# A change to a kernel

A Trainium2 kernel in Tile for eight cores. Each change is traced through the code before it is run; then its result is given, and at the end why.

## The inputs

From the reference program:

~~~python
D_MODEL = 1024
BATCH = 1
SEQ = 2048
DEPTH = 1
PLE_DIM = 256
RWKV_HEADS = 8
RWKV_HEAD_DIM = 64
RWKV_WIDTH = RWKV_HEADS * RWKV_HEAD_DIM
DECAY_LORA = 64
AAA_LORA = 64
MV_LORA = 32
GATE_LORA = 128
LNX_EPS = 64e-5
SWA_Q_HEADS = 8
SWA_KV_HEADS = 2
SWA_HEAD_DIM = 64
SWA_GROUP = SWA_Q_HEADS // SWA_KV_HEADS
SWA_WIDTH = SWA_Q_HEADS * SWA_HEAD_DIM
SWA_KV_WIDTH = SWA_KV_HEADS * SWA_HEAD_DIM
WINDOW = 128
BLOCK = 128
ATTN_SCALE = 1.0 / math.sqrt(SWA_HEAD_DIM)
REL_BUCKETS = 32
REL_MAX_DIST = 128
MIX_WIDTH = RWKV_WIDTH + SWA_WIDTH
D_FF = 4 * D_MODEL
NORM_EPS = 1e-6
RWKV_COLS = 3 * RWKV_WIDTH + DECAY_LORA + AAA_LORA + GATE_LORA
SWA_COLS = SWA_WIDTH + 2 * SWA_KV_WIDTH
IN_COLS = RWKV_COLS + SWA_COLS
kernel_name = "hymba_rwkv7_swa_sink_hybrid"
_drawn_inputs = setup_float32
def setup_float32(seed: int = 0) -> dict:
    key = jax.random.key(0)
    ks = iter(jax.random.split(key, 40))
    f32 = jnp.float32
    def nrm(shape, scale):
        return jax.random.normal(next(ks), shape, f32) * scale
    def gain(shape):
        return 1.0 + nrm(shape, 0.05)
    L, Lm1 = DEPTH, DEPTH - 1
    return {
        "x": nrm((BATCH, SEQ, D_MODEL), 1.0),
        "p": nrm((DEPTH, BATCH, SEQ, PLE_DIM), 1.0),
        "norm_mix_g": gain((L, D_MODEL)),
        "w_in": nrm((L, D_MODEL, IN_COLS), D_MODEL ** -0.5),
        "mu_shift": jax.random.uniform(next(ks), (L, RWKV_COLS), f32),
        "w0": jax.random.uniform(next(ks), (L, RWKV_WIDTH), f32, -5.0, 0.0),
        "w_up": nrm((L, DECAY_LORA, RWKV_WIDTH), 0.1),
        "a0": nrm((L, RWKV_WIDTH), 0.1),
        "a_up": nrm((L, AAA_LORA, RWKV_WIDTH), 0.5 * AAA_LORA ** -0.5),
        "g_up": nrm((L, GATE_LORA, RWKV_WIDTH), GATE_LORA ** -0.5),
        "vres_down": nrm((Lm1, D_MODEL, MV_LORA), D_MODEL ** -0.5),
        "mu_vres": jax.random.uniform(next(ks), (Lm1, MV_LORA), f32),
        "v0": 1.0 + nrm((Lm1, RWKV_WIDTH), 0.1),
        "vres_up": nrm((Lm1, MV_LORA, RWKV_WIDTH), 0.5 * MV_LORA ** -0.5),
        "k_k": 0.85 + nrm((L, RWKV_WIDTH), 0.05),
        "k_a": 1.0 + nrm((L, RWKV_WIDTH), 0.05),
        "r_k": nrm((L, RWKV_HEADS, RWKV_HEAD_DIM), 0.1),
        "lnx_g": gain((L, RWKV_WIDTH)),
        "lnx_b": nrm((L, RWKV_WIDTH), 0.01),
        "sinks": nrm((L, SWA_Q_HEADS), 1.0),
        "rel_bias": nrm((REL_BUCKETS, SWA_Q_HEADS), 0.5),
        "w_out": nrm((L, MIX_WIDTH, D_MODEL), MIX_WIDTH ** -0.5),
        "norm_mlp_g": gain((L, D_MODEL)),
        "w_ff_up": nrm((L, D_MODEL, D_FF), D_MODEL ** -0.5),
        "w_ff_down": nrm((L, D_FF, D_MODEL), D_FF ** -0.5),
        "ple_proj": nrm((L, PLE_DIM, D_MODEL), PLE_DIM ** -0.5),
        "ple_norm_g": gain((L, D_MODEL)),
        "ple_gate": nrm((L, D_MODEL, D_MODEL), D_MODEL ** -0.5),
        "final_norm_g": gain((D_MODEL,)),
    }
def setup_float32(seed=0):
    import zlib
    import numpy as np
    out = dict(_drawn_inputs(seed))
    spreads = {}
    factors = {'w_up': 3.183,
     'a0': 3.799,
     'k_k': 14.715,
     'k_a': 2.73,
     'lnx_g': 3.455,
     'lnx_b': 30.276,
     'sinks': 8.0,
     'ple_norm_g': 3.36,
     'rel_bias': 3.228}
    for name, (base, spread) in spreads.items():
        noise = np.random.default_rng([zlib.crc32(name.encode()), seed]).standard_normal(out[name].shape)
        drawn = base * np.exp(spread * noise) if base else spread * noise
        out[name] = __import__('jax').numpy.asarray(drawn.astype(out[name].dtype))
    for name, factor in factors.items():
        out[name] = (out[name] * factor).astype(out[name].dtype)
    return out
def setup_inputs():
    return {k: jnp.asarray(v).astype(jnp.bfloat16) for k, v in setup_float32(0).items()}
~~~

## The kernel

This version passes the check below. Parts that the changes do not touch are left out, as marked.

~~~python
import math
from contextlib import ExitStack
import ml_dtypes
import numpy as np
import concourse.bass as bass
from concourse import mybir
from concourse.libnrt import PhysicalAddress, get_dma_mask_from_physical, logical_to_physical_core_id
F32 = mybir.dt.float32
BF = mybir.dt.bfloat16
ACT = mybir.ActivationFunctionType
OP = mybir.AluOpType
AX = mybir.AxisListType
# ... lines 13 to 54 left out
def kernel(tc, ins, outs):
# ... lines 56 to 62 left out
    V, S, G, PE = nc.vector, nc.scalar, nc.gpsimd, nc.tensor
    def dbg(name, ap):
        if DBG is not None:
            d = nc.dram_tensor("dbg_" + name, list(ap.shape), ap.dtype, kind="Internal")
            nc.sync.dma_start(out=d[tuple(slice(None) for _ in ap.shape)], in_=ap)
            DBG.append("dbg_" + name)
    with (
        tc.sbuf_pool(name="keep", bufs=1) as kp,
# ... lines 71 to 73 left out
    ):
# ... lines 75 to 81 left out
        rp = rwx.enter_context(tc.sbuf_pool(name="rw", bufs=1))
# ... lines 83 to 87 left out
        xin = kp.tile([128, 2, 1024], BF, name="xin")
        W = rp.tile([128, 2, 4, 4, 128], BF, name="W")
        BK = rp.tile([128, 4, 4, 2, 64], BF, name="BK")
        AR = rp.tile([128, 4, 4, 2, 64], BF, name="AR")
        xh = W[:, 0, 0:2].rearrange("p a c t -> p (a c t)")
        xd = ins["x"][0]
        cb = kp.tile([128, 1280], BF, name="cb")
        ident, center, ones = cb[:, 0:128], cb[:, 128:256], cb[:, 256:384]
        mmk, ndk, adk, aok, scanm, flip = cb[:, 384:512], cb[:, 512:640], cb[:, 640:768], cb[:, 768:896], cb[:, 896:1152], cb[:, 1152:1280]
        flag = kp.tile([128, 10], F32, name="flag")
        pr = kp.tile([58, 128], BF, name="pr")
# ... lines 99 to 104 left out
        def row(eng, nm):
            src = ins[nm][0]
# ... lines 107 to 112 left out
        wcol = {}
        win_d = ins["w_in"][0].rearrange("(k p) c -> p k c", p=128)
        def load_win(gi):
            c = order[gi]
            t = wtiles[gi // 2][:, :, (gi % 2) * 256 : (gi % 2) * 256 + 256]
            nc.sync.dma_start(out=t, in_=win_d[:, :, c : c + 256])
            for half in range(2):
                wcol[c + 128 * half] = t[:, :, half * 128 : half * 128 + 128]
        lw = rp.tile([128, 2, 512], BF, name="lw")
        V.memset(lw[:], 0.0)
        gup = rp.tile([128, 512], BF, name="gup")
        hot = rp.tile([33, 768], BF, name="hot")
        rb = rp.tile([33, 8], BF, name="rb")
        snk = rp.tile([128, 8], BF, name="snk")
# ... lines 127 to 133 stand in the diff
        nc.sync.dma_start(out=xh, in_=xd[bass.ds((pid * 256 + 1920) % 2048, 128), :])
        S.dma_start(out=cb[:], in_=big_d[:, :])
        row(S, "norm_mix_g")
        row(S, "mu_shift")
        row(S, "w0")
        nc.sync.dma_start(out=flag[:], in_=flag_d[bass.ds(pid, 1), :].to_broadcast([128, 10]))
        row(G, "a0")
        row(G, "k_k")
        row(G, "k_a")
        row(G, "r_k")
        load_win(0)
        load_win(1)
        row(nc.sync, "lnx_g")
        row(nc.sync, "lnx_b")
        row(nc.sync, "norm_mlp_g")
        load_win(2)
        nc.sync.dma_start(out=lw[0:64, 0], in_=ins["w_up"][0])
        nc.sync.dma_start(out=lw[64:128, 1], in_=ins["a_up"][0])
        nc.sync.dma_start(out=gup[:], in_=ins["g_up"][0])
# ... lines 153 to 156 left out
        nc.sync.dma_start(out=rb[0:32, :], in_=ins["rel_bias"][:, :])
        nc.sync.dma_start(out=snk[:], in_=ins["sinks"][0:1, :].to_broadcast([128, 8]))
        nc.sync.dma_start(out=pin[:], in_=ins["p"][0, 0][bass.ds(pid * 256, 256), :].rearrange("(t p) f -> p t f", p=128))
        nc.sync.dma_start(out=wple[:], in_=ins["ple_proj"][0].rearrange("(k p) f -> p k f", p=128))
        nc.sync.dma_start(out=gple[:], in_=ins["ple_norm_g"][0:1, :].to_broadcast([128, 1024]))
        nc.sync.dma_start(out=gfin[:], in_=ins["final_norm_g"][:].unsqueeze(0).to_broadcast([128, 1024]))
# ... lines 163 to 166 left out
        wout_d = ins["w_out"][0].rearrange("(k p) f -> p k f", p=128)
        wup_d = ins["w_ff_up"][0].rearrange("(k p) f -> p k f", p=128)
        wdn_d = ins["w_ff_down"][0].rearrange("(k p) f -> p k f", p=128)
        wg_d = ins["ple_gate"][0].rearrange("(k p) f -> p k f", p=128)
        wout = [stream(wp, "w8k", wout_d, False, i, 5) for i in range(2)]
        wup = [stream(wp, "w8k", wup_d, False, i, 5) for i in range(3)]
        prm = kp.tile([128, 58], F32, name="prm")
        pb = bank("prb", BF, tag="sol")
        PE.transpose(pb[:, 0:58], pr[:], ident[0:58, 0:58])
        V.tensor_copy(out=prm[:], in_=pb[:, 0:58])
        nhalf = kp.tile([128, 8], F32, name="nhalf")
        V.memset(nhalf[:], -0.5)
        I32 = mybir.dt.int32
        def rstd(out, in_, eps, scale=1.0):
            n = out.free_size() if hasattr(out, "free_size") else int(np.prod(out.shape[1:]))
            nw = kp.tile([128, 3, 16], F32, name="nw", bufs=3)
# ... lines 183 to 186 left out
            for it in range(NEWTON):
                V.scalar_tensor_tensor(out=t, in0=y, scalar=-0.5, in1=y, op0=OP.mult, op1=OP.mult)
                V.tensor_mul(out=t, in0=t, in1=x)
                if it == NEWTON - 1 and scale != 1.0:
                    V.tensor_scalar(out=t, in0=t, scalar1=1.5, scalar2=scale, op0=OP.add, op1=OP.mult)
# ... lines 192 to 194 left out
        epsc = kp.tile([128, 2], F32, name="epsc")
        V.memset(epsc[:, 0:1], 64e-5)
        V.memset(epsc[:, 1:2], 1e-6)
        def rstda(out, in_, bias):
            S.activation(out=out, in_=in_, func=ACT.Ln, bias=bias)
            S.activation(out=out, in_=out, func=ACT.Exp, scale=-0.5)
# ... lines 201 to 205 left out
        prx = kp.tile([128, 40], F32, name="prx")
        o1 = off["mu_shift"]
        V.tensor_scalar(out=prx[:, 0:14], in0=prm[:, o1 : o1 + 14], scalar1=-1.0, scalar2=1.0, op0=OP.mult, op1=OP.add)
        o1 = off["w0"]
        V.tensor_scalar(out=prx[:, 14:22], in0=prm[:, o1 : o1 + 8], scalar1=0.5, scalar2=None, op0=OP.mult)
        o1 = off["k_a"]
        V.tensor_scalar(out=prx[:, 22:26], in0=prm[:, o1 : o1 + 4], scalar1=0.5, scalar2=None, op0=OP.mult)
        V.tensor_scalar(out=prx[:, 26:30], in0=prm[:, o1 : o1 + 4], scalar1=-0.5, scalar2=1.0, op0=OP.mult, op1=OP.add)
        rkm = rp.tile([128, 4, 128], BF, name="rkm")
        for j in range(4):
            V.tensor_scalar(out=rkm[:, j], in0=ones, scalar1=par("r_k", j), scalar2=None, op0=OP.mult)
        if True:
            ss = kp.tile([128, 3], F32, name="ss")
            rs = kp.tile([128, 3], F32, name="rs")
# ... lines 220 to 222 left out
            for t in (1, 2, 0):
# ... lines 224 to 226 left out
                else:
                    S.activation(out=junk, in_=xs[t], func=ACT.Square, scale=1.0 / 32.0, accum_out=ss[:, t : t + 1])
# ... lines 229 to 233 left out
            hT = rp.tile([128, 8, 384], BF, name="hT")
            for k in range(8):
                b = bank("hTb", tag=("sol", "swa")[k % 2])
                for t in (1, 2, 0):
                    PE.matmul(b[:, t * 128 : t * 128 + 128], lhsT=xs[t][:, k * 128 : k * 128 + 128], rhs=dg[:, t], start=True, stop=True, skip_group_check=True)
# ... lines 239 to 242 left out
            def proj(blk, out):
# ... lines 244 to 249 left out
                V.scalar_tensor_tensor(out=out, in0=b[:, 1:257], scalar=prx[:, blk : blk + 1], in1=m[:], op0=OP.mult, op1=OP.add)
            xwa = rp.tile([128, 256], BF, name="xwa")
            xg = rp.tile([128, 256], BF, name="xg")
            proj(12, xwa[:])
            S.activation(out=xwa[0:64, :], in_=xwa[0:64, :], func=ACT.Tanh)
            proj(13, xg[:])
            S.activation(out=xg[:], in_=xg[:], func=ACT.Tanh, scale=0.5)
            V.tensor_scalar(out=xg[:], in0=xg[:], scalar1=0.5, scalar2=0.5, op0=OP.mult, op1=OP.add)
            vT = rp.tile([128, 4, 256], BF, name="vT")
            Pend = rp.tile([128, 4, 4], F32, name="Pend")
            E = rp.tile([128, 4, 256], BF, name="E")
            Fb = rp.tile([128, 4, 256], BF, name="Fb")
            GT = rp.tile([128, 4, 4, 64], BF, name="GT")
            BKT = rp.tile([128, 4, 4, 128], BF, name="BKT")
            UV = rp.tile([128, 2, 4, 4, 64], BF, name="UV")
            Rf = rp.tile([128, 4, 4, 64], BF, name="Rf")
            idp = rp.tile([128, 4, 4, 64], BF, name="idp")
            Rg = rp.tile([128, 4, 256], BF, name="Rg")
            Z = rp.tile([128, 5, 4, 128], BF, name="Z")
            XK = rp.tile([128, 4, 4, 128], BF, name="XK")
            zero = rp.tile([128, 512], BF, name="zero")
            V.memset(zero[:], 0.0)
            V.memset(UV[:], 0.0)
            V.memset(Z[:, 0], 0.0)
            id4 = ident.unsqueeze(1).to_broadcast([128, 4, 128])
            idr = rp.tile([128, 4, 64], BF, name="idr")
            for h in range(2):
                q = slice(h * 64, h * 64 + 64)
                G.tensor_copy(out=idr[q], in_=ident[q, q].unsqueeze(1).to_broadcast([64, 4, 64]))
                G.tensor_copy(out=Z[q, 0, :, 64:128], in_=idr[q])
# ... lines 280 to 289 left out
            def m4(out, lhsT, rhs, start=True, stop=True):
                for c in range(4):
                    PE.matmul(out[:, c * 128 : c * 128 + 128], lhsT=lhsT[:, c], rhs=rhs[:, c], start=start, stop=stop, skip_group_check=True)
# ... lines 293 to 295 left out
            def evict(out, in_):
# ... lines 297 to 299 left out
                else:
                    S.copy(out=out, in_=in_)
            tags = dict(AD="t1", A4="t1", ET="t1", N2="t3", X0="t3", X3="t3", A2="t4", X1="t4", AO="t6", X2="t6")
# ... lines 303 to 307 left out
            def step(j, name, lhsT, rhs, add=None, out=None):
# ... lines 309 to 316 left out
                else:
                    if add is not None:
                        PE.matmul(b[:], lhsT=ident, rhs=add.rearrange("p j t -> p (j t)"), start=True, stop=False, skip_group_check=True)
                    m4(b, lhsT, rhs, start=add is None)
                    S.copy(out=t, in_=v4(b))
                return t
            def cstep(j, name, lhsT, rhs, add=None, block=None):
                b = bank(name + "_b", tag=("sol", "prep")[j % 2])
                fold = add is not None and j % 2 == 1
                if fold:
                    PE.matmul(b[:, 0:256], lhsT=ident, rhs=add.rearrange("p j t -> p (j t)"), start=True, stop=False, skip_group_check=True)
                for c in range(4):
                    PE.matmul(b[:, c * 64 : c * 64 + 64], lhsT=lhsT[:, c], rhs=rhs[:, c], start=not fold, stop=True, skip_group_check=True)
                b4 = b[:, 0:256].rearrange("p (j t) -> p j t", j=4)
                t = None if block is not None else sp.tile([128, 4, 64], BF, name=name, tag="c" + name, bufs=4)[:]
                for q in half if block is not None else [slice(0, 128)]:
                    dst = block[q, :, q] if block is not None else t
                    if j % 2:
                        S.copy(out=dst, in_=b4[q])
# ... lines 336 to 340 left out
            half = [slice(0, 64), slice(64, 128)]
            def prep_a(j):
                def tt(name, dt=BF):
                    return sp.tile([128, 256], dt, name=name, bufs=2)
                rT, kT, taT, Pc, Pi, kn, k2, tmp, tmp2 = (tt(n) for n in ("rT", "kT", "taT", "Pc", "Pi", "kn", "k2", "tmp", "tmp2"))
                sq = k2
                th, L = tt("th", F32), tt("L", F32)
                Pp = PPt[j % 2]
                proj(j, rT[:])
                proj(4 + j, kT[:])
                proj(8 + j, vT[:, j])
                bw = bank("lw_b")
                PE.matmul(bw[:, 0:256], lhsT=lw[:, 0, j * 128 : j * 128 + 128], rhs=xwa[:], start=True, stop=True)
# ... lines 354 to 360 stand in the diff
                S.activation(out=Pc[:], in_=L[:], func=ACT.Exp)
                S.activation(out=Pi[:], in_=L[:], func=ACT.Exp, scale=-1.0)
                S.activation(out=ch(Pp[:])[:, :, 1:64], in_=ch(L[:])[:, :, 0:63], func=ACT.Exp)
                S.activation(out=Pend[:, j], in_=ch(L[:])[:, :, 63], func=ACT.Exp)
                S.activation(out=sq[:], in_=kT[:], func=ACT.Square, scale=par("k_k", j))
                bs = bank("ss_b")
                rf = sp.tile([128, 4], F32, name="rnf", bufs=2)
                rnb = sp.tile([128, 4], BF, name="rnb", bufs=2)
                for tb in range(2):
                    PE.matmul(bs[:, tb * 2 : tb * 2 + 2], lhsT=sq[:, tb * 128 : tb * 128 + 128], rhs=ones[:, 0:128:64], start=True, stop=True, skip_group_check=True)
                V.tensor_scalar(out=rf[:], in0=bs[:, 0:4], scalar1=1e-24, scalar2=None, op0=OP.max)
                G.tensor_tensor(out=rnb[:], in0=rf[:], in1=nhalf[:, 0:4], op=OP.pow)
                rn2 = sp.tile([128, 4, 64], BF, name="rn2", bufs=2)
                G.tensor_copy(out=rn2[:], in_=rnb[:].unsqueeze(2).to_broadcast([128, 4, 64]))
                S.activation(out=tmp[:], in_=taT[:], func=ACT.Identity, scale=prx[:, 22 + j : 23 + j], bias=prx[:, 26 + j : 27 + j])
                V.tensor_scalar(out=tmp2[:], in0=taT[:], scalar1=-0.5, scalar2=-0.5, op0=OP.mult, op1=OP.add)
                return rT, kT, Pc, Pi, kn, k2, tmp, tmp2, rn2, Pp
            def prep_b(j, st):
# ... lines 379 to 381 left out
                for tb in range(2):
                    PE.matmul(bn[:, tb * 128 : tb * 128 + 128], lhsT=rn2[:, tb * 2 : tb * 2 + 2].rearrange("p a t -> p (a t)"), rhs=ident, start=True, stop=True, skip_group_check=True)
# ... lines 384 to 388 left out
                for h in range(2):
                    q = half[h]
# ... lines 391 to 400 left out
            def front(j):
                ND, AB = NDt[j], ABt[j]
                bm = [bank("mm_b", tag="sol") for h in range(2)]
                for c in range(4):
                    for h in range(2):
                        q = half[h]
# ... lines 407 to 410 left out
                ba = [bank("a_b", tag="sol") for h in range(2)]
                for c in range(4):
                    for h in range(2):
                        q = half[h]
                        PE.matmul(ba[h][q, c * 64 : c * 64 + 64], lhsT=AR[q, j, c, 0, :], rhs=BK[q, j, c, h, :], start=True, stop=True)
                D1 = sp.tile([128, 4, 64], BF, name="D1", bufs=4)
                for h in range(2):
                    q = half[h]
# ... lines 419 to 421 left out
                    S.copy(out=AB[q, :, q], in_=ba[h][q, 0:256].rearrange("p (j t) -> p j t", j=4))
                bv = bank("v_b", tag="sol")
                for c in range(4):
                    for h in range(2):
                        PE.matmul(bv[half[1 - h], c * 64 : c * 64 + 64], lhsT=vT[:, j, c * 64 : c * 64 + 64], rhs=center[:, half[h]], start=True, stop=True, skip_group_check=True)
                for h in range(2):
                    q = half[1 - h]
                    S.copy(out=UV[q, h, j], in_=bv[q, 0:256].rearrange("p (j t) -> p j t", j=4))
# ... lines 430 to 432 left out
                S.copy(out=BKT[:, j], in_=bt[:, 0:512].rearrange("p (j t) -> p j t", j=4))
# ... lines 434 to 437 left out
            def x0(j, m):
                bx = bank("x0_b", tag=("sol", "prep")[j % 2])
                for c in range(4):
                    for h in range(2):
                        q = half[h]
                        PE.matmul(bx[q, c * 128 : c * 128 + 64], lhsT=AR[:, j, c, 0, :], rhs=ident[:, q], start=True, stop=True, skip_group_check=True)
                        PE.matmul(bx[q, c * 128 + 64 : c * 128 + 128], lhsT=W[:, h, j, c, 0:64], rhs=UV[:, h, j, c, :], start=True, stop=True, skip_group_check=True)
                m["X0"] = sol("X0")[:]
                (S.copy if j % 2 else V.tensor_copy)(out=m["X0"], in_=v4(bx))
# ... lines 447 to 452 left out
            def back(j):
                for h in range(2):
                    q = half[h]
# ... lines 456 to 458 left out
                for h in range(2):
                    q = half[h]
                    PE.matmul(bg[h][q, 0:256], lhsT=ident[q, q], rhs=idp[q, j].rearrange("p j t -> p (j t)"), start=True, stop=False, skip_group_check=True)
                for c in range(4):
                    for h in range(2):
                        q = half[h]
                        PE.matmul(bg[h][q, c * 64 : c * 64 + 64], lhsT=XK[q, j, c, 0:64], rhs=BKT[q, j, c, q], start=False, stop=True, skip_group_check=True)
                for h in range(2):
                    q = half[h]
                    PE.matmul(br[h][q, 0:256], lhsT=ident[q, q], rhs=AR[q, j, :, 1, :], start=True, stop=False, skip_group_check=True)
                for c in range(4):
                    for h in range(2):
                        q = half[h]
                        last = PE.matmul(br[h][q, c * 64 : c * 64 + 64], lhsT=XK[q, j, c, 0:64], rhs=W[q, h, j, c, 64:128], start=False, stop=True, skip_group_check=True)
                for h in range(2):
                    q = half[h]
                    evict(GT[q, j], bg[h][q, 0:256].rearrange("p (j t) -> p j t", j=4))
                    evict(Rf[q, j], br[h][q, 0:256].rearrange("p (j t) -> p j t", j=4))
                return last
            wv8 = rp.tile([8, 768], BF, name="wv8")
            for i in range(2):
                b = bank("rel_b", tag="swa")
                PE.matmul(b[0:8, 0:384], lhsT=rb[:], rhs=hot[:, i * 384 : i * 384 + 384], start=True, stop=True)
                V.tensor_copy(out=wv8[:, i * 384 : i * 384 + 384], in_=b[0:8, 0:384])
            G.dma_start(out=wd[:, :], in_=wv8[:])
            biasN = rp.tile([128, 8, 256], BF, name="biasN")
            biasT = rp.tile([128, 2, 8, 128], BF, name="biasT")
            G.dma_start(out=biasN[:], in_=bass.AP(wd, 384, [[1, 128], [768, 8], [1, 256]]))
            for kb in range(2):
                G.dma_start(out=biasT[:, kb], in_=bass.AP(wd, 129 - 128 * kb, [[1, 128], [768, 8], [1, 128]]))
            biasP = rp.tile([128, 8, 128], BF, name="biasP")
# ... lines 490 to 495 stand in the diff
                    st[j] = prep_a(j)
                elif job[0] == "B":
# ... lines 498 to 503 stand in the diff
                    if nm == "X0":
                        x0(j, m)
                    elif nm == "X4":
                        step(j, nm, m[lt], m[rh], add=m[add], out=XK[:, j])
                    elif nm in ("D2", "D3", "Yd", "D4"):
                        m[nm] = cstep(j, nm, m[lt], m[rh], add=m[add] if add else None, block=D4t[j] if nm == "D4" else None)
                    else:
                        m[nm] = step(j, nm, m[lt], m[rh], add=m[add] if add else None)
            for j in range(4):
                last = back(j)
            qT = rp.tile([128, 4, 256], BF, name="qT")
            for j in range(4):
                b = bank("q_b", tag="swa")
# ... lines 517 to 520 left out
            kTT = rp.tile([128, 2, 384], BF, name="kTT")
# ... lines 522 to 525 left out
            S.copy(out=kTT[:, 0], in_=b[:, 0:384])
            for h in range(2):
                G.dma_start(out=kTT[half[h], 1], in_=kTT[half[1 - h], 0])
            va = rp.tile([128, 3, 2, 66], BF, name="va")
# ... lines 530 to 534 left out
            S.copy(out=va[:, :, :, 0:64], in_=b[:, 0:384].rearrange("p (t g d) -> p t g d", t=3, g=2))
# ... lines 536 to 540 left out
            nmx = rp.tile([128, 2, 2, 4], BF, name="nmx")
            nsk = rp.tile([128, 2, 4], BF, name="nsk")
            esk = rp.tile([128, 2, 2, 4], F32, name="esk")
            swT = kp.tile([128, 4, 256], BF, name="swT")
# ... lines 545 to 547 left out
            def local_states():
                for c2 in range(2):
                    b = bank("lz_b", tag="sol")
                    for i in range(2):
                        for j in range(4):
                            for h in range(2):
                                q = half[h]
                                col = i * 256 + j * 64
                                PE.matmul(b[q, col : col + 64], lhsT=BKT[:, j, c2 * 2 + i, q], rhs=UV[:, h, j, c2 * 2 + i, :], start=True, stop=True, skip_group_check=True)
                    evict(LZ[:, c2 * 2 : c2 * 2 + 2], b[:].rearrange("p (c j t) -> p c j t", c=2, j=4))
            def chain(c):
                bz = [bank("z_b", tag="sol") for h in range(2)]
                for j in range(4):
                    for h in range(2):
                        q = half[h]
                        if c < 3:
                            PE.matmul(bz[h][q, j * 128 : j * 128 + 128], lhsT=GT[q, j, c, :], rhs=Z[q, c, j, :], start=(j == 0), stop=False, skip_group_check=True)
                        else:
                            PE.matmul(bz[h][q, j * 128 : j * 128 + 64], lhsT=GT[q, j, c, :], rhs=Z[q, c, j, 0:64], start=(j == 0), stop=False, skip_group_check=True)
                            PE.matmul(bz[h][q, j * 128 + 64 : j * 128 + 128], lhsT=Z[q, c, j, 64:128], rhs=GT[q, j, c, :], start=False, stop=False, skip_group_check=True)
                for h in range(2):
                    q = half[h]
                    PE.matmul(bz[h][q, :].rearrange("p (j t) -> p j t", j=4)[:, :, 0:64], lhsT=ident[q, q], rhs=LZ[q, c], start=False, stop=True, skip_group_check=True)
                for h in range(2):
                    q = half[h]
                    dst = snd[q] if c == 3 else Z[q, c + 1]
                    last = (V.tensor_copy if c == 3 and h == 0 else S.copy)(out=dst, in_=bz[h][q, :].rearrange("p (j t) -> p j t", j=4))
                return last
            def logits(tb, jj):
                bs = [bank("lg_b", tag=("swa", "prep")[jj]) for h in range(2)]
                for h in range(2):
                    hs = slice(h + 4 * jj, h + 4 * jj + 3, 2)
                    b3 = bs[h][:].rearrange("p (j t) -> p j t", j=2)
                    if tb == 0:
                        PE.matmul(b3[:, :, 0:128], lhsT=flip, rhs=biasP[:, hs, :], start=True, stop=False, skip_group_check=True)
                        PE.matmul(b3[:, :, 128:256], lhsT=flip, rhs=biasN[:, hs, 128:256], start=False, stop=False, skip_group_check=True)
                    else:
                        PE.matmul(bs[h][:], lhsT=flip, rhs=biasN[:, hs, :], start=True, stop=False, skip_group_check=True)
                for i in range(2):
                    for h in range(2):
                        q = half[h]
                        j = jj * 2 + i
                        PE.matmul(bs[h][:, i * 256 : i * 256 + 256], lhsT=qT[q, j, tb * 128 : tb * 128 + 128], rhs=kTT[q, (j // 2) ^ h, tb * 128 : tb * 128 + 256], start=False, stop=True, skip_group_check=True)
                for h in range(2):
                    V.tensor_reduce(out=nmx[:, tb, h, jj * 2 : jj * 2 + 2], in_=bs[h][:].rearrange("p (j t) -> p j t", j=2), axis=AX.X, op=OP.max, negate=True)
                if jj == 1:
                    V.tensor_tensor(out=nmx[:, tb], in0=nmx[:, tb], in1=nsk[:], op=OP.min)
                    V.tensor_sub(out=esk[:, tb], in0=nmx[:, tb], in1=nsk[:])
# ... lines 596 to 602 stand in the diff
                t0 = (tb + kb) * 128
                for h in hs:
                    PE.matmul(bs[h][:], lhsT=flip, rhs=biasT[:, kb, h:8:2, :], start=True, stop=False, skip_group_check=True)
                    for j in range(4):
                        PE.matmul(bs[h][:, j * 128 : j * 128 + 128], lhsT=nmx[:, tb, h, j : j + 1].to_broadcast([128, 128]), rhs=ident, start=False, stop=False, skip_group_check=True)
                for j in range(4):
                    for h in hs:
                        q = half[h]
                        PE.matmul(bs[h][:, j * 128 : j * 128 + 128], lhsT=kTT[q, (j // 2) ^ h, t0 : t0 + 128], rhs=qT[q, j, tb * 128 : tb * 128 + 128], start=False, stop=True, skip_group_check=True)
                for h in hs:
                    S.activation(out=PT[:, kb, h], in_=bs[h][:], func=ACT.Exp, bias=flag[:, 1:2] if (tb == 0 and kb == 0) else 0.0)
            sos = {}
            def pv(tb):
                PT = PTs[tb]
                so = sos[tb] = xp.tile([128, 4, 2, 64], BF, name="so", bufs=2)
                for h in range(2):
                    b = bank("pv_b", tag="swa")
                    for j in range(4):
                        for kb in range(2):
                            PE.matmul(b[:, j * 66 : j * 66 + 65], lhsT=PT[:, kb, h, j * 128 : j * 128 + 128], rhs=va[:, tb + kb, j // 2, 0:65], start=(kb == 0), stop=(kb == 1))
# ... lines 623 to 627 left out
            def swt(tb):
                b = bank("swt_b", BF, tag="swa")
                for j in range(4):
                    PE.transpose(b[:, j * 128 : j * 128 + 128], sos[tb][:, j].rearrange("p h d -> p (h d)"), ident)
                S.copy(out=swT[:, :, tb * 128 : tb * 128 + 128], in_=b[:, 0:512].rearrange("p (j t) -> p j t", j=4))
            Y = []
            def local_outputs(h):
                Y.append(bank(("yE", "yO")[h], tag="prep"))
                PE.matmul(Y[h][:], lhsT=zero[:, 0:128], rhs=zero[:], start=True, stop=False, skip_group_check=True)
                for c in range(4):
                    t0 = (c % 2) * 64
                    for j in range(4):
                        col = (c // 2) * 256 + j * 64
                        PE.matmul(Y[h][t0 : t0 + 64, col : col + 64], lhsT=W[:, h, j, c, 64:128], rhs=UV[:, h, j, c, :], start=False, stop=False, skip_group_check=True)
            def state_outputs(c):
                t0 = (c % 2) * 64
                for j in range(4):
                    for h in range(2):
                        q = half[h]
                        col = (c // 2) * 256 + j * 64
# ... lines 648 to 660 stand in the diff
                    PE.matmul(pq[h][q, 0:256], lhsT=ident[q, q], rhs=allz[q, r, :, 0:64], start=True, stop=False, skip_group_check=True)
                for j in range(4):
                    for h in range(2):
                        q = half[h]
                        rhs = Sp[q, r, j, :] if r > 1 else allz[q, 0, j, 0:64]
                        PE.matmul(pq[h][q, j * 64 : j * 64 + 64], lhsT=allz[q, r, j, 64:128], rhs=rhs, start=False, stop=True, skip_group_check=True)
                for h in range(2):
                    q = half[h]
                    (S.copy if h else V.tensor_copy)(out=Sp[q, r + 1], in_=pq[h][q, 0:256].rearrange("p (j t) -> p j t", j=4))
                if r == 1:
                    G.tensor_scalar(out=S0[:], in0=allz[:, 0, :, 0:64], scalar1=flag[:, 3:4], scalar2=None, op0=OP.mult)
                if r < 5:
                    pick = xp.tile([128, 4, 64], BF, name="pick", bufs=2)
                    G.tensor_scalar(out=pick[:], in0=Sp[:, r + 1], scalar1=flag[:, 3 + r : 4 + r], scalar2=None, op0=OP.mult)
                    G.tensor_add(out=S0[:], in0=S0[:], in1=pick[:])
                else:
                    V.scalar_tensor_tensor(out=S0[:], in0=Sp[:, r + 1], scalar=flag[:, 3 + r : 4 + r], in1=S0[:], op0=OP.mult, op1=OP.add)
            def carried_outputs():
                for tb in range(2):
                    for j in range(4):
                        for h in range(2):
                            q = half[h]
                            col = tb * 256 + j * 64
                            if tb:
                                PE.matmul(Y[h][:, col : col + 64], lhsT=Rg[q, j, 128:256], rhs=S0[q, j, :], start=False, stop=True, skip_group_check=True)
                            else:
                                PE.matmul(Y[h][0:64, col : col + 64], lhsT=Rf[q, j, 0, :], rhs=S0[q, j, :], start=False, stop=True, skip_group_check=True)
                                PE.matmul(Y[h][64:128, col : col + 64], lhsT=Rg[q, j, 64:128], rhs=S0[q, j, :], start=False, stop=True, skip_group_check=True)
            yT = kp.tile([128, 4, 256], BF, name="yT")
            yhs = {}
            def norm(tb):
# ... lines 692 to 694 left out
                for h in range(2):
                    S.activation(out=sqy[:, h], in_=y3[h], func=ACT.Square, scale=0.125)
# ... lines 697 to 717 left out
            def embed_in():
                for tb in range(2):
                    b = bank("pT_b", BF, tag="swa")
                    for k in range(2):
                        PE.transpose(b[:, k * 128 : k * 128 + 128], pin[:, tb, k * 128 : k * 128 + 128], ident)
                    V.tensor_copy(out=pT[:, tb], in_=b[:, 0:256].rearrange("p (k t) -> p k t", k=2))
            def embed(tb):
                for n in range(2):
                    b = bank("e_b", tag="prep")
                    for k in range(2):
                        PE.matmul(b[:], lhsT=pT[:, tb, k], rhs=wple[:, k, n * 512 : n * 512 + 512], start=(k == 0), stop=(k == 1))
                    V.tensor_copy(out=er[:, tb, n * 512 : n * 512 + 512], in_=b[:])
            def embed_norm(tb):
                es = sc[:, 4 + tb : 5 + tb]
                S.activation(out=jk[:], in_=er[:, tb], func=ACT.Square, scale=1.0 / 32.0, accum_out=es)
# ... lines 733 to 749 left out
            def residual(tb):
                for n in range(2):
                    S.activation(out=jk[:, 0:512], in_=ob[tb, n][:], func=ACT.Square, scale=1.0 / 32.0, accum_out=sc[:, tb * 2 + n : tb * 2 + n + 1])
# ... lines 753 to 757 left out
            def normed(tb):
                tsl = slice(tb * 128, tb * 128 + 128)
                gm = prm[:, off["norm_mlp_g"] : off["norm_mlp_g"] + 8]
                for i in range(2):
                    b = bank("ut_b", tag="sol")
                    for k in range(4):
                        kk = i * 4 + k
                        PE.matmul(b[:, k * 128 : k * 128 + 128], lhsT=x1[:, tb, kk * 128 : kk * 128 + 128], rhs=dgx[:, tb], start=True, stop=True, skip_group_check=True)
                    if i == 0:
                        V.tensor_mul(out=uT[:, 0:4, tsl], in0=b[:].rearrange("p (k t) -> p k t", k=4), in1=gm[:, 0:4].unsqueeze(2).to_broadcast([128, 4, 128]))
                    else:
                        for k in range(4):
                            S.mul(out=uT[:, 4 + k, tsl], in_=b[:, k * 128 : k * 128 + 128], mul=gm[:, 4 + k : 5 + k])
            with tc.manual_schedule(engines={mybir.EngineType.PE}):
                local_states()
                chain(0)
                logits(0, 0)
                chain(1)
# ... lines 776 to 784 stand in the diff
                    cc.wait_inc(recv, inc, acquire=[allz[:]])
# ... lines 786 to 829 stand in the diff
        dbg("x1", x1[:])
        rwx.close()
        with tc.sbuf_pool(name="ff", bufs=1, reuse_waits="tile") as fp:
            wup += [stream(fp, "wB", wup_d, False, i, 5) for i in range(3, 8)]
            wdn = [stream(fp, "wB", wdn_d, True, i, 5) for i in range(2)]
            wdn += [stream(wp, "w8k", wdn_d, True, i, 5) for i in range(2, 7)]
            wdn += [stream(fp, "wB", wdn_d, True, 7, 5)]
# ... lines 837 to 846 stand in the diff
                S.activation(out=r[:], in_=b[:], func=ACT.Relu)
                V.tensor_mul(out=hid[:, f2 * 2 : f2 * 2 + 2].rearrange("p a t -> p (a t)"), in0=r[:], in1=r[:])
            embed_norm(0)
            embed_norm(1)
            outd = outs[0][0].rearrange("(r t p) f -> t p r f", r=8, p=128)
            def down(tb, n, mid=None):
                a = bank("dn_b", tag="prep")
                for f in range(32):
                    if f == 12 and mid is not None:
                        mid()
                    PE.matmul(a[:], lhsT=hid[:, f, tb * 128 : tb * 128 + 128], rhs=wdn[f // 4][:, f % 4, n * 512 : n * 512 + 512], start=(f == 0), stop=(f == 31))
                return a
            def tail(tb):
# ... lines 860 to 869 left out
                def transposed(n, acc):
# ... lines 871 to 875 left out
                    S.copy(out=x2T[:, n * 4 : n * 4 + 4], in_=b[:, 0:512].rearrange("p (k t) -> p k t", k=4))
# ... lines 877 to 887 left out
                for i, (lo, hi) in enumerate(blocks):
# ... lines 889 to 891 left out
                    S.activation(out=gt[:, nsl], in_=g, func=ACT.Tanh, scale=0.5)
                    V.scalar_tensor_tensor(out=gt[:, nsl], in0=gt[:, nsl], scalar=1.0, in1=ep[:, tb, nsl], op0=OP.add, op1=OP.mult)
                    V.tensor_add(out=x2[:, nsl], in0=x2[:, nsl], in1=gt[:, nsl])
                    S.activation(out=jk[:, nsl], in_=x2[:, nsl], func=ACT.Square, scale=1.0 / 32.0, accum_out=sq[:, i : i + 1])
# ... lines 896 to 927 left out
~~~

## The check

Each version is built for the chip and then run in the instruction-level simulator with its race detector on. The run must end, and the outputs must be finite and agree with the reference within bounds. A version can fail by a data race, a semaphore race, a deadlock, NaN or inf, wrong values, a read of memory that it has not written, or a refusal by the build. The simulator fills memory that was never written with NaN and refuses most reads of bytes that still belong to an earlier tile. Tile gives a tile its slot at its first write; tiles of one tag take their slots in the order in which the code first writes them, while other ready work may be reordered; a deadlock over slots is found when the kernel is built.

## Change 1, to the kernel above

~~~diff
--- before.py
+++ after.py
@@ -127,7 +127,7 @@
         pin = rp.tile([128, 2, 256], BF, name="pin")
         gple = kp.tile([128, 1024], BF, name="gple")
         gfin = kp.tile([128, 1024], BF, name="gfin")
-        wple = rp.tile([128, 2, 1024], BF, name="wple")
+        wple = kp.tile([128, 2, 1024], BF, name="wple")
         V.memset(rb[:], NEG)
         for t in range(2):
             nc.sync.dma_start(out=xin[:, t], in_=xd[bass.ds(pid * 256 + t * 128, 128), :])
@@ -354,7 +354,7 @@
                 ba = bank("la_b")
                 PE.matmul(ba[:, 0:256], lhsT=lw[:, 1, j * 128 : j * 128 + 128], rhs=xwa[:], start=True, stop=True)
                 S.activation(out=th[:], in_=bw[:, 0:256], func=ACT.Tanh, scale=0.5, bias=prx[:, 14 + j : 15 + j])
-                S.activation(out=taT[:], in_=ba[:, 0:256], func=ACT.Tanh, scale=0.5, bias=prx[:, 18 + j : 19 + j])
+                tanhs.append(S.activation(out=taT[:], in_=ba[:, 0:256], func=ACT.Tanh, scale=0.5, bias=prx[:, 18 + j : 19 + j]))
                 c2 = 0.5 * math.exp(-0.5)
                 G.tensor_scalar(out=th[:], in0=th[:], scalar1=1.0, scalar2=-c2, op0=OP.add, op1=OP.mult)
                 V.tensor_tensor_scan(out=L[:], data0=scanm, data1=th[:], initial=0.0, op0=OP.mult, op1=OP.add)
@@ -490,6 +490,7 @@
             V.tensor_scalar(out=biasP[:], in0=biasN[:, :, 0:128], scalar1=flag[:, 1:2], scalar2=None, op0=OP.add)
             ms = []
             st = {}
+            tanhs = []
             for job in ("A0", "A1", "B0", "A2", "F0", "B1", "A3", "F1", "B2", "F2", "B3", "F3"):
                 j = int(job[1])
                 if job[0] == "A":
@@ -498,6 +499,8 @@
                     prep_b(j, st[j])
                 else:
                     ms.append(front(j))
+            with tc.issue_after(tanhs[-1].ins):
+                S.preload_act_table_set("natural_log_exp_and_others")
             for nm, lt, rh, add in chain_steps:
                 for j in range(4):
                     m = ms[j]
@@ -596,7 +599,7 @@
                     S.activation(out=esk[:, tb], in_=esk[:, tb], func=ACT.Exp)
             PTs = {}
             def probs(tb, kb, tag="swa", hs=(0, 1)):
-                if kb == 0:
+                if tb not in PTs:
                     PTs[tb] = rp.tile([128, 2, 2, 512], BF, name="PT", bufs=2)
                 PT = PTs[tb]
                 bs = {h: bank("lt_b", tag=tag) for h in hs}
@@ -648,13 +651,14 @@
                         PE.matmul(Y[h][t0 : t0 + 64, col : col + 64], lhsT=Rf[q, j, c, :], rhs=Z[q, c, j, 0:64], start=False, stop=False, skip_group_check=True)
             pq = []
             def carry_queries(c):
+                o = 256 if c == 1 else 0
                 for j in range(4):
                     for h in range(2):
                         q = half[h]
-                        PE.matmul(pq[h][q, 256 + j * 64 : 320 + j * 64], lhsT=Z[q, c, j, 64:128], rhs=Rf[q, j, c, :], start=True, stop=True, skip_group_check=True)
-                for h in range(2):
-                    q = half[h]
-                    (S.copy if h else V.tensor_copy)(out=Rg[q, :, c * 64 : c * 64 + 64], in_=pq[h][q, 256:512].rearrange("p (j t) -> p j t", j=4))
+                        PE.matmul(pq[h][q, o + j * 64 : o + j * 64 + 64], lhsT=Z[q, c, j, 64:128], rhs=Rf[q, j, c, :], start=True, stop=True, skip_group_check=True)
+                for h in range(2):
+                    q = half[h]
+                    (S.copy if h else V.tensor_copy)(out=Rg[q, :, c * 64 : c * 64 + 64], in_=pq[h][q, o : o + 256].rearrange("p (j t) -> p j t", j=4))
             def prefix(r):
                 for h in range(2):
                     q = half[h]
@@ -776,9 +780,7 @@
                 logits(0, 1)
                 chain(2)
                 local_outputs(0)
-                last = chain(3)
-                with tc.issue_after(last.ins):
-                    S.preload_act_table_set("natural_log_exp_and_others")
+                chain(3)
                 with tc.collective(replica_groups=GROUPS, shared_outs=[allz[:]], sems=1) as cc:
                     (recv,) = cc.sems
                     inc = cc.remote_dma_broadcast_einops(allz[:].rearrange("p r j t -> p r (j t)"), snd[:].rearrange("p j t -> p (j t)"), remote_sem=recv, repeat="R p f -> S p R f")
@@ -786,44 +788,43 @@
                 logits(1, 0)
                 pq.extend(bank("pq", tag="sol") for h in range(2))
                 carry_queries(1)
+                carry_queries(2)
                 probs(0, 0)
-                carry_queries(2)
                 carry_queries(3)
+                logits(1, 1)
                 prefix(1)
-                logits(1, 1)
+                probs(0, 1, hs=(0,))
                 prefix(2)
-                probs(0, 1, hs=(0,))
+                probs(0, 1, hs=(1,))
                 prefix(3)
-                probs(0, 1, hs=(1,))
+                local_outputs(1)
                 prefix(4)
-                local_outputs(1)
                 state_outputs(1)
+                probs(1, 0, hs=(0,))
+                prefix(5)
                 state_outputs(2)
+                probs(1, 0, hs=(1,))
+                prefix(6)
                 state_outputs(3)
-                prefix(5)
                 pv(0)
-                prefix(6)
-                probs(1, 0)
                 carried_outputs()
                 norm(0)
                 norm(1)
                 probs(1, 1)
                 swt(0)
-                embed_in()
                 outproj(0, 0)
                 gate(0)
                 pv(1)
                 gate(1)
+                swt(1)
                 outproj(1, 0)
-                swt(1)
                 residual(0)
                 outproj(0, 1)
+                normed(0)
                 outproj(1, 1)
                 residual(1)
-                embed(0)
-                normed(0)
-                embed(1)
                 normed(1)
+                embed_in()
         dbg("yT", yT[:])
         dbg("swT", swT[:])
         dbg("ep", ep[:])
@@ -837,10 +838,12 @@
             wgate = [stream(fp, "wB", wg_d, False, i, 5) for i in range(2)]
             hid = fp.tile([128, 32, 256], BF, name="hid")
             for f2 in range(16):
+                if f2 in (5, 7):
+                    embed(f2 // 2 - 2)
                 b = bank("up_b", tag=("sol", "swa")[f2 % 2])
                 for i in range(2):
                     f = f2 * 2 + i
-                    for t0, t1 in ((0, 128), (128, 256)) if f2 < 2 else ((0, 256),):
+                    for t0, t1 in ((0, 128), (128, 256)) if f2 < 4 else ((0, 256),):
                         for k in range(8):
                             PE.matmul(b[:, i * 256 + t0 : i * 256 + t1], lhsT=wup[f // 4][:, k, (f % 4) * 128 : (f % 4) * 128 + 128], rhs=uT[:, k, t0:t1], start=(k == 0), stop=(k == 7), skip_group_check=True)
                 r = fp.tile([128, 512], BF, name="relu", bufs=3)
~~~

### Trace

1. The hunks in order, without judgement.
 - `wple` ([128, 2, 1024] BF, 4096 B per partition) moves from `rp` to `kp`.
 - The `taT` tanh is appended to `tanhs`.
 - `tanhs = []` is placed before the job loop, and `preload_act_table_set` is issued behind `tanhs[-1]` after it.
 - `probs` allocates `PT` on `tb not in PTs`.
 - `carry_queries` writes pq columns 256:512 for c=1 and 0:256 otherwise.
 - The old preload after `chain(3)` goes.
 - The PE order changes: prefix, probs, state_outputs, swt, normed and embed_in move, and `embed` leaves the block.
 - In the ff loop `embed(f2 // 2 - 2)` runs at f2 5 and 7, and the token split covers f2 < 4.

2. `wple` in `kp`. It was in `rp`, and `rwx.close()` releases `rp` before the ff loop. Its new reader, `rhs=wple[:, k, n * 512 : ...]`, runs inside `fp`. With `kp` the bytes stay owned, and the DMA `nc.sync.dma_start(out=wple[:], ...)` is the same write under the same name. While `rp` is open, the sum `kp`+`rp` is unchanged. In the ff phase the sum grows by 4 KiB. `fp` holds `hid` at 16 KiB, three `relu` at 1 KiB each, and `wB` tiles whose shape sits in a left-out helper. The total cannot be formed; `rp` alone has dozens of tiles, so the first phase is plausibly the larger.

3. Other operands of the moved `embed`. `er` is read by `embed_norm(0)`, which already ran after `rwx.close()`, so `er` outlives `rp`. `pT` is written in `embed_in` and read in `embed`; its allocation is left out. Could `pT` live in `rp`? The printed lines do not decide it, so nothing is concluded. `pin` is in `rp`, but `embed_in` still precedes the close, so its read is inside the lifetime.

4. `tanhs`. `prep_a` is a closure over a name bound before the first job "A0". A0 to A3 append four entries, so `tanhs[-1]` is the taT activation of j=3. `.ins` is the attribute that `last.ins` used on an S copy in `chain(3)`, so the object kind fits. `issue_after` adds a NoSync edge on that instruction's engine, ACT, which is also the engine of the preload. No semaphore is involved.

5. Can the earlier table switch harm a function? After j=3's tanh come Exp, Square, Identity and copies. The Trainium skill's ScalarE page says `natural_log_exp_and_others` holds both exp and ln, cheap functions sit in every set, and the compiler back end loads a set before each activation that needs one. A tanh of j=2 reordered behind the preload, or the later tanh in `tail`, would get a load. That costs time, not values. The page warns that a missing function gives silent wrong data; that per-activation load closes it. Removing the old block takes away only its NoSync edge, and no data wait.

6. `PT`. The old test `kb == 0` would allocate a second tile on the second half call. Calls now: `probs(0, 0)` allocates PTs[0]; `probs(0, 1, hs=(0,))` and `hs=(1,)` reuse it; `probs(1, 0, hs=(0,))` allocates PTs[1]; `hs=(1,)` finds tb=1 present and fills `PT[:, 0, 1]` of the same tile; `probs(1, 1)` fills kb=1. Two tiles meet `bufs=2`. `pv(0)` follows all four (kb, h) writes of tb=0, and `pv(1)` follows those of tb=1. So no unwritten quarter is read.

7. `nmx` for tb=1 is read by `probs(1, 0, ...)`. `logits(1, 0)` and `logits(1, 1)` both stand before it, and the latter contains the `OP.min` with `nsk`. For tb=0 both logits calls precede `carry_queries(1)`.

8. `carry_queries` bank use. c=1: j=0..3 write 256:320 up to 448:512, and the copies read `o : o + 256` = 256:512. c=2: 0:64 to 192:256, copies read 0:256. c=3: the same columns again. Does c=3 overwrite before c=2 is copied out? The overlap is tracked write-after-read on a pool tile, so PE waits for the S and V copies. Does `start=True` at c=2 damage c=1? The PSUM page says it clears bits over the bank's quadrants, not data, and c=1's values are complete. The V and S reads against a PE write in the same bank are serialized, since dependencies are bank-level.

9. `prefix(1)` then writes 0:256 of the same banks, and c=3 read them. Its first matmul has `start=True` over 256 columns of `[q, 0:256]`, and the four following have `start=False` onto set bits. No `carry_queries` stands between that start and its accumulations; all three precede `prefix(1)`. Rg slices 64:128, 128:192 and 192:256 are all written before `carried_outputs` reads `Rg[q, j, 64:128]` and `128:256`.

10. Prefix order stays 1 to 6. r=1 writes S0, r=2..4 add through `pick`, and r=5, 6 use V; the last writes Sp[:, 7] and reads flag column 9 of ten. `carried_outputs` comes after. `state_outputs(1)` comes after `local_outputs(1)`, so Y[1] exists and its zero start is done; c=2 and 3 follow, all before `carried_outputs`.

11. PE order and slots. `logits(1, 1)` needs two "prep" banks while Y[0] is live, as earlier `Y.append` precedes it and Y[1] still comes after; thus no more prep banks are open together than in the old order. `probs` halves take one "swa" bank each and drain through Exp. `prefix(1)` waits for `recv`, whose send depends on `chain(3)`, earlier on PE. No work that the send needs lies behind that wait.

12. Tail of the block. `residual(0)` reads `ob[tb, n]` for n=0,1 after (0,0) and (1,0), so the second argument is tb. `normed(0)` follows `residual(0)`. It takes "sol" banks one after another, each drained by V or S without later PE work. The tag of `ob` is left out, yet no cycle appears for sol, swa or prep. `swt(1)` follows `pv(1)`.

13. ff loop. 5 // 2 - 2 = 0 and 7 // 2 - 2 = 1, so each `embed` runs once, before `embed_norm(0)` and `embed_norm(1)`. It uses "prep", which the up loop's sol/swa banks do not share. For f2=2, 3 each 128-token group finishes eight k steps before the next `start=True`, so cleared bits never meet an open group; 0:128 and 128:256 cover all columns.

14. Weighing. No printed line leads to a failure. The riskiest new access is the second writer of pq columns 0:256, and the tracked copy before each rewrite closes it, with the fresh `start=True` in `prefix`. What remains open is the pool of `pT` and the ff-phase total. The forecast is that the version should pass.

Verdict before the run: it passes the check (chance of passing: 80 in 100).

### Result

The version passed the check.

## Why change 1 passed

A near version read memory that it had not written, or went out of bounds:

~~~text
concourse.bass_interp.WorkerFailure: Worker process crashed during simulation: 1 (exit code 1), 2 (exit code 1), 3 (exit code 1), 4 (exit code 1), 5 (exit code 1), 6 (exit code 1), 7 (exit code 1), 8 (exit code 1)
Worker 1 raised RuntimeError: Attempt to read data for sbuf tensor PT_1940 (id: 232) accessed memory that's potentially conflicting with
- PT_1907 (line 603, id: 231)
(The other workers' errors are in this exception's `raised`, and on stderr.)
~~~

From that version to this one:

~~~diff
--- before.py
+++ after.py
@@ -600,5 +600,5 @@
             PTs = {}
             def probs(tb, kb, tag="swa", hs=(0, 1)):
-                if kb == 0:
+                if tb not in PTs:
                     PTs[tb] = rp.tile([128, 2, 2, 512], BF, name="PT", bufs=2)
                 PT = PTs[tb]
~~~

The change splits `probs(1, 0)` into `hs=(0,)` and `hs=(1,)`. Each call writes only its own half, `PT[:, kb, h]`, yet `pv(1)` reads `PT[:, kb, h, ...]` for both halves and both kb from whatever `PTs[1]` holds.

Under `if kb == 0`, the second call would replace `PTs[1]` with a new tile. The h=0 result would stay in the abandoned tile, and the new one would get [0, 1] and, from `probs(1, 1)`, both kb=1 quarters. Its [0, 0] quarter would never be written.

With `bufs=2`, a third PT tile must take a used slot, so `pv(1)` would read bytes last owned by an earlier PT. The message says this: a read of PT_1940 met memory of PT_1907. Likely PT_1940 is the second tb=1 tile. PT_1907 is likely the abandoned tile, though the message does not say which earlier PT it is.

The one differing line, `if tb not in PTs:`, allocates once per tb: two tiles in two slots, all four quarters of each written before `pv`. The deciding rule comes from the check's statement and the message: the simulator refuses most reads of bytes that still belong to an earlier tile.

The passing kernel before the change was protected by calling `probs(1, 0)` whole; only `probs(0, 1, ...)` was split, at kb=1.

The trace in hindsight. The forecast was right. Step 6 decided it, and named the exact hazard of the near version.

Step 10 is false where it says "r=1 writes S0, r=2..4 add through `pick`": `if r < 5` also holds at r=1, so r=1 to 4 add through `pick`. The finding is unaffected.

Step 3 left the pool of `pT` open, and step 2 the ff-phase space. The pass settles that the kernel builds and that the simulator accepts those reads. Step 12 inferred the argument order of `outproj` and had no printed tag for `ob`; the run shows no deadlock there. Step 2's view that the first phase is larger was a guess and stays unsettled. Behaviour on a chip is not run.

To carry over. When a call that allocates a tile is split into several calls, check that the allocation happens once per consumer's tile, and that every part the consumer reads is written into that same tile.
